# A change to a kernel

A Trainium2 kernel in raw Bass. Each change is traced through the code before it is run; then its result is given, and at the end why.

## The inputs

From the reference program:

~~~python
D_MODEL = 2048
BATCH = 1
SEQ = 256
DEPTH = 2
N_META = 16
CHUNK = 64
Q_BLOCK = 128
NORM_EPS = 1e-6
A_HEADS = 8
A_HEAD_DIM = 128
A_Q_RANK = 512
A_KV_RANK = 256
IDX_HEADS = 16
IDX_DIM = 64
TOPK_MAX = 256
TOPK_FRAC = 4
B_HEADS = 8
B_HEAD_DIM = 128
CONV_K = 4
C_HEADS = 8
C_QK_DIM = 256
C_V_DIM = 512
ROT_BASE = 10000.0
D_FF = -(-8 * D_MODEL // (3 * 256)) * 256
A_WIDTH = A_HEADS * A_HEAD_DIM
B_WIDTH = B_HEADS * B_HEAD_DIM
HY_IN_SIZES = (A_Q_RANK, A_KV_RANK, IDX_DIM, IDX_HEADS, 3 * B_WIDTH, B_WIDTH, B_HEADS, B_HEADS)
HY_IN_COLS = sum(HY_IN_SIZES)
C_QK_WIDTH = C_HEADS * C_QK_DIM
C_V_WIDTH = C_HEADS * C_V_DIM
RET_IN_SIZES = (C_QK_WIDTH, C_QK_WIDTH, C_V_WIDTH, C_V_WIDTH)
RET_IN_COLS = sum(RET_IN_SIZES)
N_EVEN = (DEPTH + 1) // 2
N_ODD = DEPTH // 2
kernel_name = 'hybrid_dsa_gdn_retention_trunk'
_drawn_inputs = setup_inputs
def setup_inputs(seed: int = 0) -> dict:
    key = jax.random.key(seed)
    keys = iter(jax.random.split(key, 32))
    f32 = jnp.float32
    def normal(shape, scale):
        return jax.random.normal(next(keys), shape, f32) * scale
    def gain(shape):
        return 1.0 + normal(shape, 0.02)
    ne, no = N_EVEN, N_ODD
    a_log = jnp.log(jax.random.uniform(next(keys), (ne, B_HEADS), f32, 1.0, 16.0))
    dt = jnp.exp(jax.random.uniform(next(keys), (ne, B_HEADS), f32,
                                    math.log(1e-3), math.log(1e-1)))
    return {
        'x': normal((BATCH, SEQ, D_MODEL), 1.0),
        'meta_tokens': normal((N_META, D_MODEL), 1.0),
        'mix_norm_pre': gain((DEPTH, D_MODEL)),
        'mix_norm_post': gain((DEPTH, D_MODEL)),
        'ffn_norm_pre': gain((DEPTH, D_MODEL)),
        'ffn_norm_post': gain((DEPTH, D_MODEL)),
        'hy_w_in': normal((ne, D_MODEL, HY_IN_COLS), D_MODEL ** -0.5),
        'dsa_q_norm': gain((ne, A_Q_RANK)),
        'dsa_w_uq': normal((ne, A_Q_RANK, A_WIDTH), A_Q_RANK ** -0.5),
        'dsa_w_qidx': normal((ne, A_Q_RANK, IDX_HEADS * IDX_DIM), A_Q_RANK ** -0.5),
        'dsa_kv_norm': gain((ne, A_KV_RANK)),
        'dsa_w_ukv': normal((ne, A_KV_RANK, 2 * A_WIDTH), A_KV_RANK ** -0.5),
        'dsa_kidx_norm': gain((ne, IDX_DIM)),
        'gdn_conv_w': normal((ne, CONV_K, 3 * B_WIDTH), CONV_K ** -0.5),
        'gdn_a_log': a_log,
        'gdn_dt_bias': dt + jnp.log(-jnp.expm1(-dt)),
        'gdn_o_norm': gain((ne, B_HEAD_DIM)),
        'hy_w_out': normal((ne, A_WIDTH + B_WIDTH, D_MODEL), (A_WIDTH + B_WIDTH) ** -0.5),
        'ret_w_in': normal((no, D_MODEL, RET_IN_COLS), D_MODEL ** -0.5),
        'ret_w_out': normal((no, C_V_WIDTH, D_MODEL), C_V_WIDTH ** -0.5),
        'ffn_w_gate': normal((DEPTH, D_MODEL, D_FF), D_MODEL ** -0.5),
        'ffn_w_up': normal((DEPTH, D_MODEL, D_FF), D_MODEL ** -0.5),
        'ffn_w_down': normal((DEPTH, D_FF, D_MODEL), D_FF ** -0.5),
    }
def setup_inputs(seed=0):
    import zlib
    import numpy as np
    out = dict(_drawn_inputs(seed))
    spreads = {}
    factors = {'ffn_norm_post': 2.968, 'dsa_kv_norm': 4.69, 'gdn_o_norm': 8.0}
    for name, (base, spread) in spreads.items():
        noise = np.random.default_rng([zlib.crc32(name.encode()), seed]).standard_normal(out[name].shape)
        drawn = base * np.exp(spread * noise) if base else spread * noise
        out[name] = jnp.asarray(drawn.astype(out[name].dtype))
    for name, factor in factors.items():
        out[name] = (out[name] * factor).astype(out[name].dtype)
    return out
~~~

## The kernel

This version passes the check below. Parts that the changes do not touch are left out, as marked.

~~~python
from contextlib import ExitStack
import numpy as np
import concourse.bass as bass
from concourse import mybir
F32 = mybir.dt.float32
F32R = mybir.dt.float32r
ACT = mybir.ActivationFunctionType
ALU = mybir.AluOpType
AX = mybir.AxisListType
P = 128
D = 2048
META = 16
SEQ = 256
T = META + SEQ
KC = D // P
DFF = 5632
HEADS = 8
EPS = 1e-6
BLK = [(0, 128), (128, 128), (256, 16)]
ROW = [(0, 128), (128, 256), (384, 272)]
ROWS_W = 656
TOPK = 64
IDX_HEADS = 16
IDX_DIM = 64
CH = 91
NCH = 3
# ... lines 27 to 32 left out
MASKED = -1.0e30
NONCAUSAL = -3.0e38
TAKEN = -3.4e38
TAKEN_EDGE = -3.3e38
def stage_table():
    table, at = {}, [0, 0, 0]
# ... lines 39 to 47 left out
        at = [x + y for x, y in zip(at, sizes)]
    return table
LAG = 3
INDEX_Q = (12, 24, 12)
def head_at(i):
# ... lines 53 to 58 stand in the diff
    return 6 * a + 22, 11 * a + 48, 6 * a + 28, 3 * a + 11
EARLY_K = [0, 1, 2, 3, 4, 8, 9, 10, 11, 12, 13, 14]
LATE_K = [5, 6, 7, 15]
# ... lines 62 to 80 left out
class Steps:
    def __init__(self, sem, names):
        self.sem, self.names = sem, names.split()
    def after(self, name, rnd=0):
        return rnd * len(self.names) + (self.names.index(name) + 1)
def trunk(nc, a, out):
    ctx = ExitStack()
    st = stage_table()
    with ctx:
        def sb(name, shape, dt=F32, c=ctx):
            return c.enter_context(nc.sbuf_tensor(name, shape, dt))
        def sem(name):
            return ctx.enter_context(nc.semaphore(name))
# ... lines 94 to 104 left out
        ident = sb("ident", [P, P])
# ... lines 106 to 113 left out
        with ExitStack() as early:
            q_index = sb("q_index", [P, 8, T], F32, early)
        with ExitStack() as first:
# ... lines 117 to 119 left out
            cq_lo = sb("cq_lo", [P, 4, T], F32R, first)
            ckv_hi = sb("ckv_hi", [P, 2, 3 * P], F32R, first)
            ckv_lo = sb("ckv_lo", [P, 2, 3 * P], F32R, first)
# ... lines 123 to 129 stand in the diff
            gb8 = sb("gb8", [HEADS, 2, LP], F32, first)
            gsel = sb("gsel", [HEADS, 2, LP], F32, first)
            decay8 = sb("decay8", [HEADS, 4], F32, first)
# ... lines 133 to 136 left out
            gate = sb("gate", [P, T], F32, first)
            kq = sb("kq", [P, 4, LP], F32, first)
            dec = sb("dec", [P, LP], F32, first)
            state = sb("state", [P, P], F32, first)
# ... lines 141 to 146 left out
            v_h = sb("v_h", [P, 3, P], F32, first)
            dsa_s = sb("dsa_s", [P, ROWS_W], F32, first)
            p_t = sb("p_t", [P, 432], F32, first)
# ... lines 150 to 161 left out
        def carve(cursor, shape):
            n = int(np.prod(shape[1:]))
            part = flat[0:shape[0], cursor[0]:cursor[0] + n]
# ... lines 165 to 170 stand in the diff
        at = carve(c2, [CH, NCH, CH])
        at_l = carve(c2, [CH, NCH, CH])
        qk = carve(c2, [CH, NCH, CH])
# ... lines 174 to 192 left out
        ps = ctx.enter_context(nc.psum_tensor("ps", [P, 8, 512], F32))
        BK_SUM, BK_D0, BK_D1, BK_0, BK_1, BK_2, BK_3 = 2, 2, 3, 4, 5, 6, 7
# ... lines 195 to 197 left out
        const_in = sem("const_in")
# ... lines 199 to 204 left out
        drained = sem("drained")
# ... lines 206 to 216 left out
        mid_ready = sem("mid_ready")
        mid_hi_ready = sem("mid_hi_ready")
        mid_lo_ready = sem("mid_lo_ready")
# ... lines 220 to 230 stand in the diff
        CV = Steps(sem("conv_dve"), "t00 t01 t02 t03 t10 t11 t12 t13 t20 t21 t22 t23")
        CA = Steps(sem("conv_act"), "silu0 silu1 silu2 gate")
        DP = Steps(sem("dsa_pe"), "logits turned attended")
        DV = Steps(sem("dsa_dve"), "scored maxed recips y_lo")
        DA = Steps(sem("dsa_act"), "values exped probs turned y_hi")
        GP = Steps(sem("gdn_pe"), "sums spread scores turned tm0 "
                   + " ".join(f"y{i} z{i} zt{i}" for i in range(1, LEVELS - 1))
                   + f" y{LEVELS - 1} zt{LEVELS - 1} w v0 k0 v1 k1 v2 o2")
        GA = Steps(sem("gdn_act"), "squared ln rnorm decayed decmat tm0 "
                   + " ".join(f"y{i}" for i in range(1, LEVELS)) + " w vn0 vn1 vn2")
        GV = Steps(sem("gdn_dve"), "select kq kb arg masked mats at0 tt0 rows "
                   + " ".join(f"tm{i} tt{i}" for i in range(1, LEVELS - 1)) + f" tt{LEVELS - 1} s0 s1")
        GG = Steps(sem("gdn_pool"), " ".join(f"lev{i}" for i in range(1, LEVELS)))
        FP = Steps(sem("gate_pe"), "osum")
        FA = Steps(sem("gate_act"), "o ln rnorm y_hi")
        FV = Steps(sem("gate_dve"), "om0 om1 y_lo")
        RP = Steps(sem("ret_pe"), "vt0 vt1 vt2 vt3 scores o osum")
        RV = Steps(sem("ret_dve"), "s s2 recip gr y y_lo")
        RA = Steps(sem("ret_act"), "dmask vr0 vr1 vr2 vr3 g0 g1 osq g2 rooted g3 y_hi")
        RG = Steps(sem("ret_pool"), "q k pair sum")
# ... lines 251 to 269 left out
        def _(sp):
            sp.dma_start(gains[:], a["gains"]).then_inc(gains_in, 16)
            sp.dma_start(raw[:, 0], a["w_latent"][0]).then_inc(piece_in[0], 16)
            for i in range(4):
                sp.dma_start(h[:, 4 * i:4 * i + 4, :], a["x_t"][:, 4 * i:4 * i + 4, :]).then_inc(h_in[i], 16)
                if i == 0:
                    sp.dma_start(ones[:], a["ones"]).then_inc(ones_in, 16)
                if i == 1:
                    sp.dma_start(raw[:, 1], a["w_latent"][1]).then_inc(piece_in[1], 16)
            sp.dma_start(ident[:], a["ident"]).then_inc(const_in, 16)
            sp.dma_start(lat_gain[:, :], a["lat_gain"]).then_inc(const_in, 16)
            sp.dma_start(levels[:], a["levels"]).then_inc(const_in, 16)
# ... lines 282 to 287 stand in the diff
            base = st["latent"][0]
            with sp.Fori(1, 4) as i:
                for s in range(2):
                    load(s, FULL, a["w_latent"][ds1(2 * i + s)], base + 2 * i + s)
# ... lines 292 to 311 left out
            def ffn(layer):
                for half in range(2):
                    n = 2 * layer + half
                    base = st[f"up{n}"][0]
# ... lines 316 to 318 left out
                    base = st[f"down{n}"][0]
# ... lines 320 to 323 left out
            sp.wait_ge(products, st["up0"][1])
            sp.dma_start(rope[:], a["rope"]).then_inc(const1_in, 16)
            sp.dma_start(lg[:], a["log_gamma"]).then_inc(const1_in, 16)
            base = st["ret_in"][0]
            with sp.Fori(0, 6 * HEADS) as i:
                for s in range(2):
                    load(s, FULL, a["w_ret_in"][ds1(2 * i + s)], base + 2 * i + s)
            base = st["ret_out"][0]
            with sp.Fori(0, KC) as i:
                for s in range(2):
                    load(s, FULL, a["w_ret_out"][ds1(2 * i + s)], base + 2 * i + s)
            ffn(1)
            for k0, k1 in ((0, 4), (4, 8), (8, 12), (12, 14), (14, 16)):
# ... lines 337 to 343 stand in the diff
            return [(0, P), (T - P, P), (P, T - 2 * P)] if FROM[norm] == 0 else [(META, P), (T - P, P)]
        def square_slot(norm, k):
# ... lines 346 to 348 left out
        def _(pe):
            def mm(o, lhs, rhs, start, stop):
                return nc.tensor.matmul(o, lhs, rhs, start=start, stop=stop)
            def multiply(o, slot, w0, n, xh, xl, start=True, stop=True, before=None, behind=None, piece=None):
# ... lines 353 to 367 left out
            def open_tile(piece, tile):
                pe.wait_ge(lo_ready, 2 * piece + 1)
                if not (isinstance(tile, int) and tile < 2):
                    pe.wait_ge(drained, tile - 1)
            def sum_of(norm, k):
# ... lines 373 to 377 left out
                mm(ps[:, BK_SUM, t0:T], ones[:], square_slot(norm, k), first,
                   isinstance(k, int) and k == KC - 1).then_inc(summed, 1)
# ... lines 380 to 411 left out
            def fresh_pair(base, tile0, norm, t0):
                behind = 1 if norm else 10
                pe.wait_ge(lo_ready, 2 * base + 1)
                for k in range(KC + behind):
# ... lines 416 to 424 left out
                    if norm == 0 and k < KC:
                        half = fresh_lo(norm, k, t0)
# ... lines 427 to 434 left out
                    if norm and k < KC:
                        half = fresh_lo(norm, k, t0)
# ... lines 437 to 439 left out
            def from_x(stage, n_pairs, norm=None, t0=0):
                base, _, tile0 = st[stage]
# ... lines 442 to 459 left out
                with pe.Fori(start, n_pairs) as i:
                    for s in range(2):
                        open_tile(base + 2 * i + s, tile0 + 2 * i + s)
                        multiply(ps[:, s, t0:T], s, 0, KC, xh, xl, piece=base + 2 * i + s).then_inc(products, 1)
            def out_proj(stage, n_sub, n_chunks, width, src_hi, src_lo, t0, norm, ready):
                base, _, tile0 = st[stage]
                def tile(i, s, fresh):
                    for sub in range(n_sub):
                        slot = (n_sub * s + sub) % 2
                        if sub == 0:
                            open_tile(base + n_sub * (2 * i + s), tile0 + 2 * i + s)
                        else:
                            pe.wait_ge(lo_ready, 2 * (base + n_sub * (2 * i + s) + sub) + 1)
                        multiply(ps[:, s, t0:T], slot, 0, n_chunks,
# ... lines 474 to 476 left out
                                 piece=base + n_sub * (2 * i + s) + sub).then_inc(products, 1)
# ... lines 478 to 489 left out
            pe.wait_ge(const_in, CONSTS0)
            pe.wait_ge(cleared, 1)
            def part(i, s, k0, k1):
# ... lines 493 to 495 left out
                last = multiply(ps[:, s % 2, 0:T], s % 2, k0, k1 - k0, lambda k: x_hi[:, k0 + k],
                                lambda k: x_lo[:, k0 + k], k0 == 0, k1 == KC, piece=piece + s)
# ... lines 498 to 514 stand in the diff
                multiply(ps[:, 0, 0:T], 0, 0, 4, lambda k: cq_hi[:, k], lambda k: cq_lo[:, k]).then_inc(products, 1)
            def dsa_kv(i):
                piece, _, tile, _ = dsa_at(i)
# ... lines 518 to 520 left out
                for b in range(3):
                    o = ps[:, BK_D0, b * P:(b + 1) * P]
# ... lines 523 to 529 left out
            def dsa_logits(i):
                pe.wait_ge(drained, dsa_at(i)[2] + 2)
                pe.wait_ge(DA.sem, DA.after("values", i))
                for b, (q0, n) in enumerate(BLK):
                    keys = ROW[b][1]
# ... lines 535 to 725 left out
            pe.wait_ge(LA.sem, LA.after("squared"))
            for k in range(4):
                mm(ps[:, BK_D1, 0:T], ones[:], q_index[:, k], k == 0, k == 3)
# ... lines 729 to 739 stand in the diff
            pe.wait_ge(LV.sem, LV.after("lo"))
            for t in range(8):
                open_tile(INDEX_Q[0] + t // 4, INDEX_Q[2] + t)
                if t % 4 == 2:
                    pe.wait_ge(lo_ready, 2 * (INDEX_Q[0] + t // 4) + 2)
                multiply(ps[:, t % 2, 0:T], t // 4, 4 * (t % 4), 4, lambda k: cq_hi[:, k], lambda k: cq_lo[:, k]
                         ).then_inc(products, 1)
            pe.wait_ge(drained, INDEX_Q[2] + 8)
            def columns():
                pe.wait_ge(LV.sem, LV.after("scan2"))
                for w in range(2):
                    for n in range(NCH):
                        c0 = (w * NCH + n) * HEADS
                        last = nc.tensor.transpose(ps[0:CH, BK_2, c0:c0 + HEADS], gb8[:, w, n * CH:(n + 1) * CH],
                                                   ident[0:HEADS, 0:HEADS])
# ... lines 755 to 761 stand in the diff
                piece, _, tile, _ = LAST_AT[f"mix{n}"]
                if k0 == 0:
                    open_tile(piece, tile)
# ... lines 765 to 868 left out
            base, _, tile0 = st["ret_in"]
# ... lines 870 to 928 left out
        def _(act):
# ... lines 930 to 939 left out
            def split_next(stage, i, q, per_round, width, parts=(0, 1)):
                base, sig, _ = st[stage]
# ... lines 942 to 1065 left out
            act.wait_ge(const_in, CONSTS0)
            act.wait_ge(drained, 8)
            nc.scalar.activation(q_index[:, 0:7], lat[:, 0:7], ACT.Square).then_inc(LA.sem, 1)
            act.wait_ge(LP_.sem, LP_.after("summed"))
            for r, (bank, width) in enumerate(((BK_D1, 4 * P), (BK_0, 2 * P), (BK_1, P))):
                last = nc.scalar.activation(kq[:, 1 + r, 0:T], ps[:, bank, 0:T], ACT.Sqrt, scale=1.0 / width,
                                            bias=eps_col[:, 0:1])
            last.then_inc(LA.sem, 1)
            split_head(0, 2)
            act.wait_ge(LV.sem, LV.after("norm_q"))
            nc.scalar.activation(cq_hi[:], lat[:, 0:4], ACT.Copy).then_inc(LA.sem, 1)
            act.wait_ge(LV.sem, LV.after("norm_kv"))
            nc.scalar.activation(ckv_hi[:, :, 0:T], lat[:, 4:6], ACT.Copy).then_inc(LA.sem, 1)
            split_head(0, 3)
            split_head(0, 4)
            def take_index(t):
                act.wait_ge(products, INDEX_Q[1] + t + 1)
                act.wait_ge(drained, INDEX_Q[2] + t)
                nc.scalar.activation(q_index[:, t], ps[:, t % 2, 0:T], ACT.Copy).then_inc(drained, 1)
            act.wait_ge(LV.sem, LV.after("shifted"))
# ... lines 1086 to 1088 left out
            split_hi(INDEX_Q[0] // 2 + 1, FULL, 1, INDEX_Q[1] - 1)
            act.wait_ge(LV.sem, LV.after("abs"))
# ... lines 1091 to 1093 left out
            split_hi(INDEX_Q[0] // 2 + 2, FULL, 0, INDEX_Q[1] + 2, 2)
            act.wait_ge(LA.sem, LA.after("exp"))
            nc.scalar.activation(gsel[:, 1, 0:T], gsel[:, 1, 0:T], ACT.Ln, bias=eps_col[0:HEADS, 1:2]).then_inc(LA.sem, 1)
            take_index(4)
            take_index(5)
            nc.scalar.activation(decay8[:, 2:3], decay8[:, 0:1], ACT.Exp).then_inc(LA.sem, 1)
# ... lines 1100 to 1116 stand in the diff
                    if s < 2:
                        act.wait_ge(GV.sem, GV.after("kq", g))
                    else:
                        act.wait_ge(GP.sem, GP.after("turned", g))
                nc.scalar.activation(qkv[:, s, 0:T], conv_acc[:, s], ACT.Silu).then_inc(CA.sem, 1)
            def gate_of(i, f):
                act.wait_ge(drained, head_at(i)[2] + 4)
                if f is not None:
                    act.wait_ge(FV.sem, FV.after("om1", f))
                nc.scalar.activation(gate[:], r_post[:], ACT.Silu).then_inc(CA.sem, 1)
# ... lines 1127 to 1130 left out
            def dsa_exp(i):
                act.wait_ge(DV.sem, DV.after("maxed", i))
                for b, (q0, n) in enumerate(BLK):
                    c0, keys = ROW[b]
                    last = nc.scalar.activation(dsa_s[0:n, c0:c0 + keys], dsa_s[0:n, c0:c0 + keys], ACT.Exp,
                                                bias=mx[0:n, b:b + 1], accum_out=rs[0:n, b:b + 1])
                last.then_inc(DA.sem, 1)
            def dsa_probs(i):
                act.wait_ge(DV.sem, DV.after("recips", i))
                for b, (q0, n) in enumerate(BLK):
                    c0, keys = ROW[b]
# ... lines 1142 to 1144 left out
            def dsa_turned(i):
                act.wait_ge(DP.sem, DP.after("turned", i))
                nc.scalar.activation(p_t[:, 0:416], ps[:, BK_D0, 0:416], ACT.Copy)
                nc.scalar.activation(p_t[0:16, 416:432], ps[0:16, BK_D0, 416:432], ACT.Copy).then_inc(DA.sem, 1)
            def dsa_y(i):
                act.wait_ge(DP.sem, DP.after("attended", i))
                apart()
                nc.scalar.activation(y_hi[:, ds1(i), :], ps[:, BK_D1, 0:T], ACT.Copy).then_inc(DA.sem, 1)
# ... lines 1153 to 1155 left out
                act.wait_ge(GP.sem, GP.after("sums", i))
# ... lines 1157 to 1412 left out
            base, _, tile0 = st["ret_in"]
# ... lines 1414 to 1420 left out
            def ret_round(i, last):
# ... lines 1422 to 1430 left out
                for s in range(12):
# ... lines 1432 to 1453 left out
                    if s == 11:
                        silu_g(2)
                        act.wait_ge(RP.sem, RP.after("osum", i))
                        nc.scalar.activation(ret_r[:], ps[:, BK_2, 0:SEQ], ACT.Sqrt, scale=1.0 / (4 * P),
                                             bias=eps_col[:, 0:1]).then_inc(RA.sem, 1)
# ... lines 1459 to 1467 left out
        def _(dve):
# ... lines 1469 to 1575 left out
            def take_tile(i, s):
# ... lines 1577 to 1579 left out
                if s < 3:
                    V.tensor_tensor(conv_in[:, s, 3:3 + T], ps[:, s % 2, 0:T], r_pre[:], ALU.mult
                                    ).then_inc(drained, 1)
                else:
                    if not first:
                        dve.wait_ge(CA.sem, CA.after("gate", i - 1))
                    V.tensor_tensor(r_post[:], ps[:, s % 2, 0:T], r_pre[:], ALU.mult).then_inc(drained, 1)
            def conv(i, s, taps):
                for k in taps:
                    if k == 0:
                        dve.wait_ge(drained, head_at(i)[2] + s + 1)
                        if not (isinstance(i, int) and i == 0):
# ... lines 1592 to 1594 left out
                    else:
                        dve.wait_ge(CV.sem, CV.after(f"t{s}{k - 1}", i))
                        V.scalar_tensor_tensor(conv_acc[:, s], conv_in[:, s, k:k + T], conv_w[:, ds1(i), s, k:k + 1],
# ... lines 1598 to 1603 stand in the diff
            split_lo_part(0, 2, range(4))
            dve.wait_ge(LV.sem, LV.after("recip"))
            for k in range(4):
                last = V.scalar_tensor_tensor(lat[:, k], lat[:, k], lat_gain[:, k:k + 1], kq[:, 1, 0:T],
                                              ALU.mult, ALU.mult)
            last.then_inc(LV.sem, 1)
            V.scalar_tensor_tensor(kidx[:], lat[:, 6], lat_gain[:, 6:7], kq[:, 3, 0:T], ALU.mult, ALU.mult)
            for k in range(4, 6):
                last = V.scalar_tensor_tensor(lat[:, k], lat[:, k], lat_gain[:, k:k + 1], kq[:, 2, 0:T],
                                              ALU.mult, ALU.mult)
            last.then_inc(LV.sem, 1)
            dve.wait_ge(LA.sem, LA.after("hi_kv"))
            V.tensor_tensor(cq_lo[:], lat[:, 0:4], cq_hi[:], ALU.subtract)
            V.tensor_tensor(ckv_lo[:, :, 0:T], lat[:, 4:6], ckv_hi[:, :, 0:T], ALU.subtract).then_inc(LV.sem, 1)
# ... lines 1618 to 1622 left out
            V.tensor_copy(gb8[:, 1, 0:T], lat[32:32 + HEADS, 7]).then_inc(LV.sem, 1)
            take_tile(0, 3)
            dve.wait_ge(LV.sem, LV.after("shifted"))
            V.tensor_scalar(gsel[:, 0, 0:T], gsel[:, 0, 0:T], decay8[:, 1:2], None, ALU.add).then_inc(LV.sem, 1)
            dve.wait_ge(LV.sem, LV.after("dt"))
            V.tensor_scalar(gb8[:, 0, 0:T], gsel[:, 0, 0:T], 0.0, None, ALU.max).then_inc(LV.sem, 1)
            V.scalar_tensor_tensor(gsel[:, 1, 0:T], gsel[:, 0, 0:T], -1.0, gsel[:, 0, 0:T], ALU.mult, ALU.min
                                   ).then_inc(LV.sem, 1)
# ... lines 1631 to 1633 left out
            V.tensor_scalar(gb8[:, 1, 0:T], gb8[:, 1, 0:T], 1.0, None, ALU.add).then_inc(LV.sem, 1)
            dve.wait_ge(LV.sem, LV.after("one"))
            V.reciprocal(gb8[:, 1, 0:T], gb8[:, 1, 0:T]).then_inc(LV.sem, 1)
# ... lines 1637 to 1639 left out
            V.tensor_tensor(gb8[:, 0, 0:T], gb8[:, 0, 0:T], gsel[:, 1, 0:T], ALU.add).then_inc(LV.sem, 1)
            dve.wait_ge(LA.sem, LA.after("a_exp"))
            V.tensor_scalar(decay8[:, 3:4], decay8[:, 2:3], -1.0, None, ALU.mult).then_inc(LV.sem, 1)
            dve.wait_ge(LV.sem, LV.after("nea"))
            V.tensor_scalar(gsel[:, 0, 0:T], gb8[:, 0, 0:T], decay8[:, 3:4], None, ALU.mult).then_inc(LV.sem, 1)
            dve.wait_ge(LV.sem, LV.after("decay"))
            for n in range(NCH):
                c = slice(n * CH, (n + 1) * CH)
                V.tensor_tensor_scan(gb8[:, 0, c], ones[0:HEADS, 0:CH], gsel[:, 0, c], 0.0, ALU.mult, ALU.add
# ... lines 1649 to 1692 stand in the diff
                dve.wait_ge(products, dsa_at(i)[1] + 1)
                V.tensor_copy(q_h, ps[:, 0, 0:T]).then_inc(drained, 1)
            def dsa_take_k(i):
                dve.wait_ge(products, dsa_at(i)[1] + 2)
                V.tensor_copy(k_h, ps[:, 1, 0:T]).then_inc(drained, 1)
            def dsa_score(i):
                dve.wait_ge(DP.sem, DP.after("logits", i))
                for b, (q0, n) in enumerate(BLK):
                    c0, keys = ROW[b]
                    src = ps[0:n, BK_D0, 128 * b:128 * b + keys] if b < 2 else ps[0:n, BK_D1, 0:keys]
# ... lines 1703 to 1705 left out
                dve.wait_ge(DV.sem, DV.after("scored", i))
                for b, (q0, n) in enumerate(BLK):
                    c0, keys = ROW[b]
# ... lines 1709 to 1722 left out
            def bank(b):
# ... lines 1724 to 1726 left out
            def gdn_select(i):
                V.tensor_scalar(gsel[:], gb8[:], ident[0:HEADS, ds1(i)], None, ALU.mult).then_inc(GV.sem, 1)
# ... lines 1729 to 1760 left out
                dve.wait_ge(GV.sem, GV.after("at0", i))
# ... lines 1762 to 1778 left out
                dve.wait_ge(CA.sem, CA.after("gate", i))
# ... lines 1780 to 1798 left out
                        dve.wait_ge(LP_.sem, LP_.after("columns"))
# ... lines 1800 to 2008 left out
            base, sig, tile0 = st["ret_in"]
            def ret_finish(i):
                dve.wait_ge(RV.sem, RV.after("recip", i))
# ... lines 2012 to 2024 left out
            def ret_round(i):
                first = isinstance(i, int) and i == 0
                for s in range(12):
# ... lines 2028 to 2048 left out
                    elif s < 8:
                        if s > 4:
                            dve.wait_ge(RP.sem, RP.after(f"vt{s - 5}", i))
                        V.tensor_tensor(v_t, tile, r_pre[:], ALU.mult).then_inc(drained, 1)
                    else:
                        V.tensor_tensor(ret_g[:, s - 8], ps[:, s % 2, META:T], r_pre[:, META:T], ALU.mult
                                        ).then_inc(drained, 1)
# ... lines 2056 to 2077 left out
        def _(pool):
            G = nc.gpsimd
            G.memset(eps_col[:, 0:1], EPS)
            G.memset(eps_col[:, 1:2], 1.0)
            G.memset(scratch[:], 1.0)
            G.memset(ckv_hi[:, :, T:3 * P].bitcast(F32), 0.0)
            G.memset(ckv_lo[:, :, T:3 * P].bitcast(F32), 0.0)
            G.memset(conv_in[:, :, 0:3], 0.0)
            G.memset(qkv[:, :, T:LP], 0.0)
# ... lines 2087 to 2103 stand in the diff
                if l == 1:
                    pool.wait_ge(GV.sem, GV.after("tt0", i))
                else:
                    pool.wait_ge(GP.sem, GP.after(f"y{l - 1}", i))
# ... lines 2108 to 2125 stand in the diff
            def square_sum(norm):
                t0 = FROM[norm]
                def add(k, slot):
                    pool.wait_ge(squared, KC * norm + k + 1)
                    if isinstance(k, int) and k == 0:
                        G.tensor_copy(sq_sum[:, t0:T], sq[:, slot, t0:T]).then_inc(summed, 1)
                    else:
                        pool.wait_ge(summed, KC * norm + k)
                        G.tensor_tensor(sq_sum[:, t0:T], sq_sum[:, t0:T], sq[:, slot, t0:T], ALU.add
# ... lines 2135 to 2145 left out
            with pool.Fori(0, HEADS) as i:
                for s, (dst, t0) in enumerate(((q_rot, META), (k_rot, 0))):
                    pool.wait_ge(drained, tile0 + 12 * i + 2 * s + 2)
                    G.tensor_tensor(dst[:, 0], rot_a[:, 0, t0:T], dst[:, 0], ALU.subtract)
                    G.tensor_tensor(dst[:, 1], rot_a[:, 1, t0:T], dst[:, 1], ALU.add).then_inc(RG.sem, 1)
                pool.wait_ge(RA.sem, RA.after("osq", i))
                G.tensor_tensor(ret_sq[:, 0:2], ret_sq[:, 0:2], ret_sq[:, 2:4], ALU.add).then_inc(RG.sem, 1)
                pool.wait_ge(RG.sem, RG.after("pair", i))
                G.tensor_tensor(ret_sq[:, 0], ret_sq[:, 0], ret_sq[:, 1], ALU.add).then_inc(RG.sem, 1)
# ... lines 2155 to 2161 left out
def kernel(**inputs):
# ... lines 2163 to 2171 left out
    arrays = {
# ... lines 2173 to 2191 left out
    def pairs(m):
# ... lines 2193 to 2197 left out
    arrays["gains"] = np.stack([by_chunk(n) for n in norms], 1)
    kn = g["dsa_kidx_norm"][0]
    arrays["lat_gain"] = np.concatenate([by_chunk(g["dsa_q_norm"][0]), by_chunk(g["dsa_kv_norm"][0]),
                                         np.concatenate([kn, kn])[:, None], g["gdn_o_norm"][0][:, None]], 1)
    cw = g["gdn_conv_w"][0].reshape(4, 3, HEADS, P)
    arrays["conv_w"] = cw.transpose(3, 2, 1, 0)
    arrays["decay8"] = np.stack([g["gdn_a_log"][0], g["gdn_dt_bias"][0]], 1)
    arrays["ones"] = np.ones((P, P), np.float32)
    arrays["ident"] = np.eye(P, dtype=np.float32)
# ... lines 2207 to 2212 stand in the diff
    log_gamma = np.log(1.0 - 2.0 ** (-5.0 - np.arange(HEADS)))
    arrays["log_gamma"] = np.tile(log_gamma.astype(np.float32), (P, 1))
    rel = np.full((P, 416), 1.0e9, np.float32)
    for (c0, q0, nq), (k0, nk) in zip(RROW, BLK):
        dist = (META + q0 + np.arange(nq))[None, :] - (k0 + np.arange(nk))[:, None]
        rel[:nk, c0:c0 + nq] = np.where(dist >= 0, dist, 1.0e9)
    arrays["rel"] = rel
    arrays = {k: np.ascontiguousarray(v) for k, v in arrays.items()}
# ... lines 2221 to 2228 left out
~~~

## The check

Each version is built for the chip and then run in the instruction-level simulator with its race detector on. The run must end, and the outputs must be finite and agree with the reference within bounds. A version can fail by a data race, a semaphore race, a deadlock, NaN or inf, wrong values, a read of memory that it has not written, or a refusal by the build. The simulator fills memory that was never written with NaN and refuses most reads of bytes that still belong to an earlier tile.

## Change 1, to the kernel above

~~~diff
--- before.py
+++ after.py
@@ -53,6 +53,15 @@
     if isinstance(i, int) and i < LAG:
         return [(8, 16, 8, 4), (14, 32, 20, 7), (18, 40, 24, 9)][i]
     return 6 * i + 6, 11 * i + 18, 6 * i + 12, 3 * i + 3
+HALF0, LAST2, FOLD0, FOLD2, FULL1 = 0, 8, 10, 11, 12
+N_DOTS = FULL1 + IDX_HEADS
+INDEX_AT = {(1, s): (2 * s, 2 * s + 1) for s in range(6)}
+INDEX_AT.update({(1, s): (FULL1 + s - 6,) for s in range(6, 16)})
+INDEX_AT.update({(2, s): (FULL1 + 10 + 2 * s, FULL1 + 11 + 2 * s) for s in range(3)})
+TOP_AT = {(1, 8 + m): (0, m) for m in range(TOPK // 8)}
+TOP_AT.update({(2, 4 + m): (1, m) for m in range(TOPK // 8)})
+def scored_after(c):
+    return c + 1 if c < LAST2 else c - 3
 def dsa_at(a):
     if isinstance(a, int) and a > HEADS - LAG:
         return LAST_AT[f"dsa{a}"]
@@ -123,7 +132,10 @@
             kidx = sb("kidx", [P, T], F32, first)
             bias = sb("bias", [P, ROWS_W], F32, first)
             lat_gain = sb("lat_gain", [P, 8], F32, first)
-            widx = sb("widx", [P, 3, IDX_HEADS], F32, first)
+            widx = sb("widx", [P, IDX_HEADS], F32, first)
+            widx0 = sb("widx0", [P, IDX_HEADS // 2], F32, first)
+            fold = sb("fold", [P, 26], F32, first)
+            fold_w = sb("fold_w", [P, 2, 16], F32, first)
             levels = sb("levels", [CH, LEVELS, CH], F32, first)
             upto = sb("upto", [CH, CH], F32, first)
             conv_w = sb("conv_w", [P, HEADS, 3, 4], F32, first)
@@ -165,6 +177,8 @@
             cursor[0] += n
             assert cursor[0] <= KC * T
             return part if len(shape) == 2 else part.rearrange("p (x y) -> p x y", x=shape[1])
+        q_some = [gate[:, 0:2 * P], v_h[:, 1:3, :].rearrange("p c t -> p (c t)")]
+        q_last = state[:, :]
         c1 = [0]
         lat = carve(c1, [P, 8, T])
         c2 = [0]
@@ -220,11 +234,12 @@
         out_done = sem("out_done")
         LA = Steps(sem("lat_act"), "squared rooted hi_q hi_kv beta_exp exp ln a_exp decayed")
         LP_ = Steps(sem("lat_pe"), "summed index_w columns")
-        LV = Steps(sem("lat_dve"), "recip norm_q norm_kv lo shifted dt max abs one packed softplus nea decay "
+        LV = Steps(sem("lat_dve"), "pairs recip norm_q norm_kv lo shifted dt max abs one packed softplus nea decay "
                    "scan0 scan1 scan2 widx cols01 cols3")
         dots = sem("dots")
         relued = sem("relued")
         scored = sem("scored")
+        packed = sem("packed")
         TV = Steps(sem("top_dve"), " ".join(f"m{i} r{i}" for i in range(TOPK // 8)) + " chosen")
         causal = sem("causal")
         bias_done = sem("bias_done")
@@ -282,6 +297,7 @@
             sp.dma_start(upto[:], a["upto"]).then_inc(const_in, 16)
             sp.dma_start(conv_w[:], a["conv_w"]).then_inc(const_in, 16)
             sp.dma_start(decay8[:, 0:2], a["decay8"]).then_inc(const_in, 16)
+            sp.dma_start(fold[:], a["fold"]).then_inc(const_in, 16)
             def load(slot, width, src, piece):
                 sp.wait_ge(lo_ready, 2 * (piece - 1))
                 sp.dma_start(raw[:, slot, 0:width], src).then_inc(piece_in[slot], 16)
@@ -337,7 +353,7 @@
                 sp.wait_ge(h_ready, 3 * KC + k1)
                 sp.dma_start(out[:, k0:k1, :], h[:, k0:k1, META:T]).then_inc(out_done, 16)
             sp.wait_ge(out_done, 5 * 16)
-        CONSTS0 = 6 * 16
+        CONSTS0 = 7 * 16
         CONSTS1 = 2 * 16
         FROM = [0, 0, 0, 0, 0, META, META, META]
         def token_blocks(norm):
@@ -498,17 +514,36 @@
                 if k1 == KC:
                     last.then_inc(products, 1)
             def index_pair(i, slot):
-                if not isinstance(i, int) or i not in (1, 2) or (i == 2 and slot >= 8):
-                    return
-                for c in range(2 * slot, 2 * slot + 2):
-                    c += 2 * IDX_HEADS * (i - 1)
-                    b, n_head = divmod(c, IDX_HEADS)
-                    q0, n = BLK[b]
-                    half = IDX_DIM * (n_head % 2)
+                for c in INDEX_AT.get((i, slot), ()) if isinstance(i, int) else ():
                     if c >= 2:
                         pe.wait_ge(relued, c - 1)
-                    mm(ps[0:n, BK_D0 + c % 2, 0:ROW[b][1]], q_index[half:half + IDX_DIM, n_head // 2, q0:q0 + n],
-                       kidx[half:half + IDX_DIM, 0:ROW[b][1]], True, True).then_inc(dots, 1)
+                    bank = BK_D0 + c % 2
+                    if c < FOLD0:
+                        half = slice(IDX_DIM * (c % 2), IDX_DIM * (c % 2) + IDX_DIM)
+                        if c < LAST2:
+                            o, q, keys = ps[:, bank, 0:P], q_some[c // 4][half, c // 2 % 2 * P:c // 2 % 2 * P + P], P
+                            pe.wait_ge(packed, 4 * (c // 2) + 4)
+                        else:
+                            o, q, keys = ps[:, bank, 0:T], q_last[half, :], T
+                            pe.wait_ge(packed, 16)
+                        mm(o, q, kidx[half, 0:keys], True, True).then_inc(dots, 1)
+                    elif c == FOLD0:
+                        pe.wait_ge(scored, scored_after(LAST2 - 1))
+                        for q in range(2):
+                            part64 = slice(64 * q, 64 * q + 64)
+                            last = mm(ps[0:64, bank, 0:P], ident[part64, part64], v_h[part64, 0, :], q == 0, q == 1)
+                        last.then_inc(dots, 1)
+                    elif c == FOLD2:
+                        pe.wait_ge(LV.sem, LV.after("widx"))
+                        pe.wait_ge(relued, FOLD0)
+                        for q in range(2):
+                            last = mm(ps[0:16, bank, 0:T], fold_w[:, q, :], dsa_s[:, q * T:(q + 1) * T], q == 0, q == 1)
+                        last.then_inc(dots, 1)
+                    else:
+                        n_head = c - FULL1
+                        half = slice(IDX_DIM * (n_head % 2), IDX_DIM * (n_head % 2) + IDX_DIM)
+                        mm(ps[:, bank, 0:2 * P], q_index[half, n_head // 2, P:2 * P], kidx[half, 0:2 * P], True, True
+                           ).then_inc(dots, 1)
             def dsa_q(i):
                 piece, _, tile, _ = dsa_at(i)
                 open_tile(piece, tile)
@@ -729,11 +764,11 @@
             for k in range(2):
                 mm(ps[:, BK_0, 0:T], ones[:], q_index[:, 4 + k], k == 0, k == 1)
             mm(ps[:, BK_1, 0:T], ones[:], q_index[:, 6], True, True).then_inc(LP_.sem, 1)
-            for b, (q0, n) in enumerate(BLK):
-                last = nc.tensor.transpose(ps[0:n, BK_3, 16 * b:16 * b + 16], lat[0:16, 7, q0:q0 + n],
-                                           ident[0:16, 0:16])
-            last.then_inc(LP_.sem, 1)
             part(0, 0, 4, 16)
+            for b in range(2):
+                nc.tensor.transpose(ps[:, BK_3, 16 * b:16 * b + 16], lat[0:16, 7, b * P:(b + 1) * P], ident[0:16, 0:16])
+            pe.wait_ge(LV.sem, LV.after("pairs"))
+            mm(ps[:, BK_3, 32:34], v_h[0:16, 1, :], fold[0:16, 24:26], True, True).then_inc(LP_.sem, 1)
             part(0, 1, 0, 16)
             part(0, 2, 0, 16)
             part(0, 3, 0, 16)
@@ -755,7 +790,7 @@
                 last.then_inc(LP_.sem, 1)
             mixer_body(1, 0, None, None)
             mixer_body(2, 1, 0, None)
-            pe.wait_ge(relued, 3 * IDX_HEADS)
+            pe.wait_ge(relued, N_DOTS)
             with pe.Fori(0, HEADS - LAG) as i:
                 mixer_body(i + 3, i + 2, i + 1, i)
             def mix(n, k0, k1):
@@ -1100,17 +1135,19 @@
             take_index(6)
             take_index(7)
             def index_pair(i, slot):
-                if not isinstance(i, int) or i not in (1, 2) or (i == 2 and slot >= 8):
-                    return
-                for c in range(2 * slot, 2 * slot + 2):
-                    c += 2 * IDX_HEADS * (i - 1)
-                    b = c // IDX_HEADS
-                    n, keys, at0 = BLK[b][1], ROW[b][1], T * (c % 2)
+                for c in INDEX_AT.get((i, slot), ()) if isinstance(i, int) else ():
+                    bank, at0 = BK_D0 + c % 2, T * (c % 2)
                     act.wait_ge(dots, c + 1)
-                    if c >= 2:
-                        act.wait_ge(scored, c - 1)
-                    nc.scalar.activation(dsa_s[0:n, at0:at0 + keys], ps[0:n, BK_D0 + c % 2, 0:keys],
-                                         ACT.Relu).then_inc(relued, 1)
+                    if c == FOLD0:
+                        nc.scalar.activation(p_t[0:64, 0:P], ps[0:64, bank, 0:P], ACT.Copy).then_inc(relued, 1)
+                    elif c == FOLD2:
+                        nc.scalar.activation(p_t[64:80, 0:T], ps[0:16, bank, 0:T], ACT.Copy).then_inc(relued, 1)
+                    else:
+                        keys = P if c < LAST2 else T if c < FOLD0 else 2 * P
+                        if 2 <= c < FOLD0 or c >= FULL1 + 2:
+                            act.wait_ge(scored, scored_after(c - 2))
+                        nc.scalar.activation(dsa_s[:, at0:at0 + keys], ps[:, bank, 0:keys], ACT.Relu
+                                             ).then_inc(relued, 1)
             def silu(i, s, g):
                 act.wait_ge(CV.sem, CV.after(f"t{s}3", i))
                 if g is not None:
@@ -1598,6 +1635,10 @@
                                                conv_acc[:, s], ALU.mult, ALU.add).then_inc(CV.sem, 1)
             split_lo_part(0, 1, range(4))
             dve.wait_ge(const_in, CONSTS0)
+            dve.wait_ge(drained, 8)
+            V.tensor_tensor(v_h[0:16, 1, :].rearrange("p (m q) -> p m q", m=8),
+                            lat[0:16, 7, 2 * P:T].unsqueeze(1).to_broadcast([16, 8, 16]),
+                            fold[0:16, 16:24].unsqueeze(2).to_broadcast([16, 8, 16]), ALU.mult).then_inc(LV.sem, 1)
             dve.wait_ge(LA.sem, LA.after("rooted"))
             V.reciprocal(kq[:, 1:4, 0:T], kq[:, 1:4, 0:T]).then_inc(LV.sem, 1)
             take_tile(0, 0)
@@ -1649,44 +1690,50 @@
                                      ).then_inc(LV.sem, 1)
             dve.wait_ge(LP_.sem, LP_.after("index_w"))
             w_scale = (IDX_HEADS * IDX_DIM) ** -0.5
-            V.tensor_scalar(widx[:, 0:2], ps[:, BK_3, 0:32].rearrange("p (b t) -> p b t", b=2), w_scale, None,
-                            ALU.mult)
-            V.tensor_scalar(widx[0:16, 2], ps[0:16, BK_3, 32:48], w_scale, None, ALU.mult).then_inc(LV.sem, 1)
+            for q in range(2):
+                V.tensor_scalar(widx0[64 * q:64 * q + 64, :].rearrange("p (m e) -> p m e", e=2),
+                                ps[64:P, BK_3, 0:16].rearrange("p (m t e) -> p m t e", t=2, e=2)[:, :, q, :], w_scale,
+                                None, ALU.mult)
+            V.tensor_scalar(widx[:], ps[:, BK_3, 16:32], w_scale, None, ALU.mult)
+            V.tensor_tensor(fold_w[:], fold[:, 0:16].unsqueeze(1).to_broadcast([P, 2, 16]),
+                            ps[:, BK_3, 32:34].unsqueeze(2).to_broadcast([P, 2, 16]), ALU.mult).then_inc(LV.sem, 1)
             conv(0, 2, range(4))
             dve.wait_ge(LV.sem, LV.after("scan2"))
             def index_pair(i, slot):
-                if not isinstance(i, int) or i not in (1, 2):
+                if not isinstance(i, int):
                     return
-                for c in range(2 * slot, 2 * slot + 2):
-                    if i == 2 and slot >= 8:
-                        break
-                    c += 2 * IDX_HEADS * (i - 1)
-                    b, n_head = divmod(c, IDX_HEADS)
-                    n, (c0, keys) = BLK[b][1], ROW[b]
-                    acc = bias[0:n, c0:c0 + keys]
+                for c in INDEX_AT.get((i, slot), ()):
+                    if LAST2 <= c < FULL1:
+                        continue
                     dve.wait_ge(relued, c + 1)
-                    one, w = dsa_s[0:n, T * (c % 2):T * (c % 2) + keys], widx[0:n, b, n_head:n_head + 1]
-                    if n_head == 0:
+                    keys = P if c < LAST2 else 2 * P
+                    one = dsa_s[:, T * (c % 2):T * (c % 2) + keys]
+                    acc, w = (v_h[:, 0, :], widx0[:, c:c + 1]) if c < LAST2 else (
+                        bias[:, P:3 * P], widx[:, c - FULL1:c - FULL1 + 1])
+                    if c in (0, FULL1):
                         V.tensor_scalar(acc, one, w, None, ALU.mult).then_inc(scored, 1)
                     else:
-                        dve.wait_ge(scored, c)
+                        dve.wait_ge(scored, scored_after(c - 1))
                         V.scalar_tensor_tensor(acc, one, w, acc, ALU.mult, ALU.add).then_inc(scored, 1)
-                b = 2 * (i - 1) + slot // 8 - 1
-                m = slot % 8
-                if b < 0:
+                if (i, slot) not in TOP_AT:
                     return
-                n, (c0, keys) = BLK[b][1], ROW[b]
-                acc = bias[0:n, c0:c0 + keys]
+                rnd, m = TOP_AT[i, slot]
+                n, acc = [(80, p_t[0:80, 0:T]), (P, bias[:, P:3 * P])][rnd]
                 if m == 0:
-                    dve.wait_ge(causal, b + 1)
+                    dve.wait_ge(causal, 2 + rnd)
                 else:
-                    dve.wait_ge(TV.sem, TV.after(f"r{m - 1}", b))
+                    dve.wait_ge(TV.sem, TV.after(f"r{m - 1}", rnd))
                 V.max(top8[0:n, :], acc).then_inc(TV.sem, 1)
-                dve.wait_ge(TV.sem, TV.after(f"m{m}", b))
+                dve.wait_ge(TV.sem, TV.after(f"m{m}", rnd))
                 V.match_replace(acc, top8[0:n, :], acc, TAKEN).then_inc(TV.sem, 1)
                 if m == TOPK // 8 - 1:
-                    dve.wait_ge(TV.sem, TV.after(f"r{m}", b))
-                    V.tensor_scalar(acc, acc, TAKEN_EDGE, MASKED, ALU.is_gt, ALU.mult).then_inc(TV.sem, 1)
+                    dve.wait_ge(TV.sem, TV.after(f"r{m}", rnd))
+                    if rnd == 0:
+                        V.tensor_scalar(bias[64:P, 0:P], p_t[0:64, 0:P], TAKEN_EDGE, MASKED, ALU.is_gt, ALU.mult)
+                        V.tensor_scalar(bias[0:16, 3 * P:ROWS_W], p_t[64:80, 0:T], TAKEN_EDGE, MASKED, ALU.is_gt,
+                                        ALU.mult).then_inc(TV.sem, 1)
+                    else:
+                        V.tensor_scalar(acc, acc, TAKEN_EDGE, MASKED, ALU.is_gt, ALU.mult).then_inc(TV.sem, 1)
             def dsa_lo(i, s, width):
                 split_lo(s % 2, width, dsa_at(i)[0] + s)
             def dsa_take_q(i):
@@ -2087,17 +2134,30 @@
             G.memset(kq[:, 0:2, T:LP], 0.0)
             G.memset(gb8[:, :, T:LP], 0.0)
             G.memset(conv_acc[:, 2, 0:P], 0.0)
+            G.memset(p_t[0:64, P:T], NONCAUSAL)
+            G.memset(bias[0:64, 0:P], 0.0)
             G.memset(gsel[:, :, T:LP], 0.0).then_inc(cleared, 1)
+            for t in range(8):
+                pool.wait_ge(drained, INDEX_Q[2] + t + 1)
+                G.tensor_copy(q_some[t // 4][:, 64 * (t % 4):64 * (t % 4) + 64], q_index[:, t, 64:P]).then_inc(packed, 1)
+                G.tensor_copy(q_last[:, 16 * t:16 * t + 16], q_index[:, t, 2 * P:T]).then_inc(packed, 1)
+            def hide_folded():
+                pool.wait_ge(relued, FOLD2 + 1)
+                G.affine_select(out=p_t[0:64, 0:P], in_=p_t[0:64, 0:P], pattern=[[-1, P]], compare_op=ALU.is_ge,
+                                fill=NONCAUSAL, base=64, channel_multiplier=1).then_inc(causal, 1)
+                pool.wait_ge(causal, 1)
+                G.affine_select(out=p_t[0:80, 0:T], in_=p_t[0:80, 0:T], pattern=[[-1, T]], compare_op=ALU.is_ge,
+                                fill=NONCAUSAL, base=2 * P - 64, channel_multiplier=1).then_inc(causal, 1)
             def hide_later(b):
                 q0, n = BLK[b]
                 acc = bias[0:n, ROW[b][0]:ROW[b][0] + ROW[b][1]]
-                pool.wait_ge(scored, IDX_HEADS * (b + 1))
+                pool.wait_ge(scored, scored_after(N_DOTS - 1))
                 G.affine_select(out=acc, in_=acc, pattern=[[-1, ROW[b][1]]], compare_op=ALU.is_ge, fill=NONCAUSAL,
                                 base=q0, channel_multiplier=1).then_inc(causal, 1)
             def finish_bias(b):
                 q0, n = BLK[b]
                 acc = bias[0:n, ROW[b][0]:ROW[b][0] + ROW[b][1]]
-                pool.wait_ge(TV.sem, TV.after("chosen", b))
+                pool.wait_ge(TV.sem, TV.after("chosen", b % 2))
                 G.affine_select(out=acc, in_=acc, pattern=[[-1, ROW[b][1]]], compare_op=ALU.is_ge, fill=MASKED,
                                 base=q0, channel_multiplier=1).then_inc(bias_done, 1)
             def level(i, l):
@@ -2108,18 +2168,15 @@
                 G.tensor_tensor(at_l, at, levels[:, l].unsqueeze(1).to_broadcast([CH, NCH, CH]), ALU.mult
                                 ).then_inc(GG.sem, 1)
             for l in range(1, LEVELS):
-                if l == 5:
-                    hide_later(0)
+                if l == 3:
+                    hide_folded()
                 level(0, l)
+            finish_bias(0)
+            finish_bias(2)
             hide_later(1)
             for l in range(1, LEVELS):
-                if l == 2:
-                    finish_bias(0)
-                if l == 5:
-                    hide_later(2)
-                    finish_bias(1)
                 level(1, l)
-            finish_bias(2)
+            finish_bias(1)
             with pool.Fori(2, HEADS) as i:
                 for l in range(1, LEVELS):
                     level(i, l)
@@ -2207,6 +2264,9 @@
     j, i = np.arange(CH)[:, None], np.arange(CH)[None, :]
     arrays["levels"] = np.stack([((i >> l) % 2 == 1) & ((j >> l) == (i >> l) - 1) for l in range(LEVELS)], 1).astype(np.float32)
     arrays["upto"] = (j <= i).astype(np.float32)
+    row, head = np.arange(P)[:, None], np.arange(P)[:, None]
+    arrays["fold"] = np.concatenate([(row % 16 == np.arange(16)) * (IDX_HEADS * IDX_DIM) ** -0.5,
+                                     head // 2 == np.arange(8), head % 2 == np.arange(2)], 1).astype(np.float32)
     inv = 1.0 / (np.float32(10000.0) ** np.linspace(0.0, 1.0, P, dtype=np.float32))
     ang = np.arange(T, dtype=np.float32)[None, :] * inv.astype(np.float32)[:, None]
     arrays["rope"] = np.stack([np.cos(ang), np.sin(ang)], 1).astype(np.float32)
~~~

### Trace

1. Hunks in order.
- Constants: `FOLD0=10`, `FOLD2=11`, `FULL1=12`, `N_DOTS=28`, `INDEX_AT`, `TOP_AT`, `scored_after`.
- SBUF: `widx` shrinks; `widx0`, `fold`, `fold_w` are new.
- Aliases: `q_some` = `gate[:, 0:256]` and `v_h[:, 1:3]`; `q_last` = `state`.
- `LV` gains "pairs"; new semaphore `packed`.
- SP: DMA of `fold`; `CONSTS0` = 7·16.
- PE `index_pair`: 28 dots in banks 2/3, two of them folds.
- PE: two transposes and a matmul into `BK_3` move behind `part(0, 0, 4, 16)`.
- PE: final wait becomes `relued >= 28`.
- ACT `index_pair`: Relu to `dsa_s`, folds copied to `p_t`.
- DVE: "pairs" writes `v_h[0:16, 1]`.
- DVE: `widx0`, `widx`, `fold_w`; scoring and two top-k rounds.
- Pool: two memsets, packing copies, `hide_folded`, new waits, new order.
- Host: `fold`, 26 columns.

2. Counts. `const_in` has ident, lat_gain, levels, upto, conv_w, decay8, fold: 7 DMAs, 112. `packed`: two per t, 16 in all. Dot c<8 reads pack columns for t = 2(c//2) and 2(c//2)+1 and waits for 4, 4, 8, 8, 12, 12, 16, 16, which covers them. `scored`: c=0..7 gives 1..8, c=12..27 gives 9..24, equal to `scored_after`. c=13 waits `scored_after(12)=9`; `hide_later(1)` waits 24. `INDEX_AT` runs c=0..11 (slots 0-5), 12..21 (slots 6-15), 22..27 (body 2, slots 0-2). `dots` and `relued` both reach 28.

3. "pairs" position. It is the first printed `LV` increment, before the reciprocal. It reads `lat[0:16, 7]` behind `drained >= 8`, the same count ACT uses for `lat`. Can it close a cycle? PE waits on "pairs" only after tile 8's product; DVE reaches "pairs" with `const_in` and `drained >= 8`, neither behind that PE wait. `take_tile(0, 0)` needs the product that `part(0, 0, 4, 16)` issues before the wait. No cycle.

4. Is `v_h[0:16, 1]` overwritten by Pool (t=4..7, `q_some[1]`) while the matmul into `ps[:, BK_3, 32:34]` reads it? Pool waits `drained >= 12+4+1`, posted by `take_index(4)` after the index product, a matmul issued later on PE. The Trainium skill, "TensorE: Matmul & The Clock Gate", states that matmuls complete in program order, so the read is over.

5. `gate` as `q_some[0]`. Pool writes it after `drained >= 13`; dots c=0..3 read it in body 1, slots 0-1. `gate_of(i, f)` writes `gate[:]`. The PE call `mixer_body(i + 3, i + 2, i + 1, i)` and `dve` waiting `CA.after("gate", i)` do not show in which stage gate(0) falls: the ACT body order is left out. ACT's Relu of c=3 follows dot 3, so any later `gate_of` is ordered. `state` is read by c=8, 9 in slot 4 of body 1; its first writer in the GDN stage is not printed. `v_h` is rewritten by `dsa_values`, also not printed; the passing code already borrowed `dsa_s` and banks 2/3 in bodies 1-2 and held PE at `relued` before body 3.

6. Dots c=0..9. c=0: bank 2, `q_some[0][0:64, 0:128]`, rows = (pair t=0, tokens 64..127) and (t=1), head parity 0, so heads 0 and 2. `widx0[64q.., m, e]` takes head 4m+2q+e: column c=2m+e gives c=0 → heads 0, 2; c=7 → heads 13, 15, matching t=6, 7, parity 1. PE waits `relued >= c-1` for bank reuse; ACT waits `scored_after(c-2)` for `dsa_s` reuse: c=8 waits 7, c=9 waits 8. Both close. The input starts at partition 64 with 64 partitions and is a single PSUM input.

7. Fold2, c=11, bank 3. Waits `relued >= 10` cover the Relus of c=8, 9 in `dsa_s[:, 0:544]` (within 656). Row p = 16t + token, head 2t+q; `ps[:, BK_3, 32+q]` = sum over heads with head//2 = t, head%2 = q of the weight, times the scale in `fold[:, 0:16]`. Correct. Does Relu c=12 overwrite `dsa_s[:, 0:256]` under that read? ACT has waited `dots >= 12` at c=11 and `dots >= 13` at c=12. Closed. c=14 waits `scored_after(12)=9`.

8. Fold0, c=10, bank 2. It waits `scored >= 8` and `relued >= 9`. It then issues

`mm(ps[0:64, bank, 0:P], ident[part64, part64], v_h[part64, 0, :], q == 0, q == 1)`

for q=0 and q=1, back to back with no wait. q=0 has operands at partitions 0..63, K=64, row tile 0; q=1 has operands at 64..127, row tile 64. Both write `ps[0:64, 2, 0:128]`, the same bank and quadrants. The Trainium skill, "PSUM — Partial Sum Buffer", states that different row tiles cannot access one bank at once, that software must synchronise them, and that two such writes raise a collision or give wrong sums. The first matmul carries no increment, and nothing waits between the two. This is a PSUM bank conflict on every schedule. By contrast the K=64 dots alternate row halves with alternating banks (`c % 2` for both, FULL1 even), and fold2 uses full 128-row operands.

9. Neighbours of c=10: c=9 writes bank 3; c=8 (bank 2) is closed by `relued >= 9`. c=12 into bank 2 waits `relued >= 11`.

10. Pool masks. `hide_folded` waits `relued >= 12`, covering both copies. First select keeps key ≤ 64+p on rows 0..63. Second keeps key ≤ 192+p: rows 64..79 are tokens 256..271; rows 0..63 keep columns 0..127 and already hold NONCAUSAL beyond from the memset. `causal >= 1` orders the two selects; the memset of `p_t[0:64, P:T]` has no own increment and is ordered only through `cleared` on a later memset, which PE waits for, and so through dots to `relued`. DVE round 0 waits `causal >= 2`, round 1 waits 3.

11. Liveness of Pool order. `hide_folded` sits before `level(0, 3)` and needs slot 5; round 0 begins at slot 8 of body 1. `finish_bias(0)` needs slot 15; `hide_later(1)` needs body 2 slot 2 and precedes `level(1, 1)`; round 1 starts at slot 4. The placement of slots against GDN levels is left out, so a cycle is not shown. `finish_bias(0)` and `(2)` wait round 0, `(1)` round 1; the `bias_done` reader is not printed. Tokens 0..63 keep all causal keys: bias 0 from the memset, then masked.

12. Space: `fold` 104 B, `fold_w` 128 B, `widx0` 32 B, against 128 B released; small.

13. Weighing. Counts, values and printed waits agree. The one fault certain from printed lines is step 8: two unsynchronised matmuls from row tiles 0 and 64 accumulating into bank 2. It is reached in body 1, slot 5. Possible but unshown: races on `gate` or `state`, or a cycle through Pool. The forecast is a PSUM bank conflict reported as a data race.

Verdict before the run: it fails with a data race (chance of passing: 35 in 100).

### Result

The version failed with a data race.

~~~text
PsumBankConflict: PSUM bank conflict (core 0): PE WRITE(ps) and the earlier PE WRITE(ps) both use PSUM bank 2, partitions 0-31, and nothing orders them: the earlier instruction is PE instruction #839 and engine PE is only synchronized with PE instructions through #826. PSUM collision: two Tensor Engine matmuls from different row tiles (stationary operands at SBUF partitions 0 and 64, tiling mode 64x64) write the same PSUM bank quadrant (partitions 0-63 and 0-63) without ordering. The PE array runs different row tiles of one tiling mode concurrently; on trn2 this is NRT error 1004 (PSUM_COLLISION) at 4 or more fp32 columns per matmul and silently wrong sums at 1-2 columns.
Prior Instruction I-1504 :  PE Matmult wait:S[scored]>=8 out=[dt.float32@ps_set+1024:[[4096, 64], [1, 128]]] in=[dt.float32@v_h_set:[[384, 64], [1, 128]], dt.float32@ident_set:[[128, 64], [1, 64]]] start_tensor_calc=True stop_tensor_calc=False tile_size=(64, 64) tile_position=(0, 0) 
Current Instruction I-1505 :  PE Matmult out=[dt.float32@ps_set+1024:[[4096, 64], [1, 128]]] in=[dt.float32@v_h_set+24576:[[384, 64], [1, 128]], dt.float32@ident_set+8256:[[128, 64], [1, 64]]] start_tensor_calc=False stop_tensor_calc=True tile_size=(64, 64) tile_position=(64, 0)  update:S[dots]++1
~~~

## Trying a fix

Step 8 found this fault. I-1504 and I-1505 are its q=0 and q=1 matmuls at c == FOLD0, `tile_position` (0, 0) and (64, 0), sharing bank 2. Using all 128 stationary rows for both keeps the accumulation in one row tile, without splitting the group.

~~~diff
--- before.py
+++ after.py
@@ -532,5 +532,5 @@
                         for q in range(2):
                             part64 = slice(64 * q, 64 * q + 64)
-                            last = mm(ps[0:64, bank, 0:P], ident[part64, part64], v_h[part64, 0, :], q == 0, q == 1)
+                            last = mm(ps[0:64, bank, 0:P], ident[:, part64], v_h[:, 0, :], q == 0, q == 1)
                         last.then_inc(dots, 1)
                     elif c == FOLD2:
~~~

`ident[:, part64]` selects rows 64q to 64q+63 of the full `v_h[:, 0, :]`, so the two products still sum both halves. Both matmuls start at partition 0 with K=128, and queue order is enough. `scored >= 8` already covers all 128 written rows. Counts and space stay the same. The remaining risk is a fault hidden behind this one, such as reuse of `gate` or `state`, or a Pool wait cycle; their left-out neighbours keep the chance below certainty. Chance of passing: 80 in 100.

The patched version passed the check.

The run confirms that this build ends without a race and with values in bounds; the patched version was not run on a chip. The patch cures the fault: both matmuls of the fold use full 128-row operands, so no second row tile is left, and no wait is added. It gives up no part of the change. The risks named for `gate`, `state` and Pool rested on left-out lines, and none showed.

## Why change 1 failed

The deciding rule is in the Trainium skill, "PSUM — Partial Sum Buffer": matmuls from different row tiles of one tiling mode must not write one bank quadrant unsynchronised. The fold's lines are new. The earlier dots used both halves too, but alternated banks by `c % 2` and waited for `relued >= c - 1`. By that page a chip would be harmed: at 128 columns it reports error 1004 (not run on a chip).

The trace in hindsight. Step 8 decided it, with the right pair, bank and rule. One claim in step 10 is false: the memset of `p_t[0:64, P:T]` is "ordered only through `cleared`". The later Pool copies that increment `packed`, which PE awaits before the dots, give the same kind of path.

Steps 5 and 11 rested on left-out lines: where `gate_of` (itself printed) is called, the later writers of `state` and `v_h`, and the slot placement against the Pool order. The patched version leaves those lines unchanged and passed, so the simulator found no race or cycle there. The trace named races on `gate` or `state` and a cycle through Pool only as possible, and claimed no second fault.

To carry over. When a change adds matmuls whose operands start at different partitions with fewer than 128 rows, list the bank and output partitions of each. Writes from two row tiles of one tiling mode to the same bank quadrant need a wait or an explicit drain between them, even within one accumulation group; otherwise give them different banks, or put both into one row tile as the patch does.
